# A change to a kernel

A Trainium2 kernel in raw Bass. Each change is traced through the code before it is run; then its result is given, and at the end why.

## The inputs

From the reference program:

~~~python
D_MODEL = 1024
BATCH = 1
SEQ = 256
DEPTH = 2
CHUNK = 64
Q_BLOCK = 128
ROPE_THETA = 10000.0
EPS = 1e-6
A_HEADS = 4
A_HEAD_DIM = 64
A_V_DIM = 2 * A_HEAD_DIM
B_HEADS = 8
B_KV_HEADS = 2
B_HEAD_DIM = 64
WINDOW = 128
WINDOW_CHUNKS = WINDOW // CHUNK
A_Q = A_HEADS * 2 * A_HEAD_DIM
A_K = A_HEADS * 2 * A_HEAD_DIM
A_V = A_HEADS * A_V_DIM
B_Q = B_HEADS * B_HEAD_DIM
B_K = B_KV_HEADS * B_HEAD_DIM
B_V = B_KV_HEADS * B_HEAD_DIM
L0_IN = A_Q + A_K + A_V + B_Q + B_K + B_V
L0_OUT = A_V + B_Q
L0_SPLIT = (A_Q, A_Q + A_K, A_Q + A_K + A_V, A_Q + A_K + A_V + B_Q,
            A_Q + A_K + A_V + B_Q + B_K)
C_HEADS = 16
C_Q_RANK = 256
C_KV_RANK = 128
C_NOPE = 64
C_ROPE = 32
C_V = 64
C_QK = C_NOPE + C_ROPE
C_IN = C_Q_RANK + C_KV_RANK + C_ROPE
C_OUT = C_HEADS * C_V
D_FF = 2816
N_EXPERTS = 8
TOP_K = 2
D_FF_EXPERT = 3584
kernel_name = "hybrid_diff_swa_mla_moe_trunk"
_drawn_inputs = setup_inputs
def setup_inputs(seed: int = 0) -> dict:
    key = jax.random.key(seed)
    ks = jax.random.split(key, 32)
    def w(k, shape, fan_in):
        return jax.random.normal(k, shape, jnp.float32) * fan_in ** -0.5
    def gain(k, n):
        return 1.0 + 0.05 * jax.random.normal(k, (n,), jnp.float32)
    return {
        "x": jax.random.normal(ks[0], (BATCH, SEQ, D_MODEL), jnp.float32),
        "l0_norm_attn": gain(ks[1], D_MODEL),
        "l0_w_in": w(ks[2], (D_MODEL, L0_IN), D_MODEL),
        "l0_a_q_norm": gain(ks[3], A_HEAD_DIM),
        "l0_a_k_norm": gain(ks[4], A_HEAD_DIM),
        "l0_a_lambda": 0.1 * jax.random.normal(ks[5], (4, A_HEAD_DIM), jnp.float32),
        "l0_a_subln": gain(ks[6], A_V_DIM),
        "l0_b_q_norm": gain(ks[7], B_HEAD_DIM),
        "l0_b_k_norm": gain(ks[8], B_HEAD_DIM),
        "l0_b_sinks": 0.5 * jax.random.normal(ks[9], (B_HEADS,), jnp.float32),
        "l0_w_out": w(ks[10], (L0_OUT, D_MODEL), L0_OUT),
        "l0_norm_ffn": gain(ks[11], D_MODEL),
        "l0_ffn_w_gu": w(ks[12], (D_MODEL, 2 * D_FF), D_MODEL),
        "l0_ffn_w_down": w(ks[13], (D_FF, D_MODEL), D_FF),
        "l1_norm_attn": gain(ks[14], D_MODEL),
        "l1_c_w_in": w(ks[15], (D_MODEL, C_IN), D_MODEL),
        "l1_c_q_lora_norm": gain(ks[16], C_Q_RANK),
        "l1_c_kv_lora_norm": gain(ks[17], C_KV_RANK),
        "l1_c_w_uq": w(ks[18], (C_Q_RANK, C_HEADS * C_QK), C_Q_RANK),
        "l1_c_w_ukv": w(ks[19], (C_KV_RANK, C_HEADS * (C_NOPE + C_V)), C_KV_RANK),
        "l1_c_q_norm": gain(ks[20], C_QK),
        "l1_c_k_norm": gain(ks[21], C_QK),
        "l1_c_w_out": w(ks[22], (C_OUT, D_MODEL), C_OUT),
        "l1_norm_ffn": gain(ks[23], D_MODEL),
        "l1_router": w(ks[24], (D_MODEL, N_EXPERTS), D_MODEL),
        "l1_exp_w_gu": w(ks[25], (N_EXPERTS, D_MODEL, 2 * D_FF_EXPERT), D_MODEL),
        "l1_exp_w_down": w(ks[26], (N_EXPERTS, D_FF_EXPERT, D_MODEL), D_FF_EXPERT),
    }
def setup_inputs(seed=0):
    import zlib
    import numpy as np
    out = dict(_drawn_inputs(seed))
    spreads = {}
    factors = {'l0_b_q_norm': 4.691,
     'l0_b_k_norm': 4.711,
     'l0_b_sinks': 8.0,
     'l1_c_q_lora_norm': 3.955,
     'l1_c_kv_lora_norm': 3.08,
     'l1_c_q_norm': 8.0,
     'l1_c_k_norm': 4.146}
    for name, (base, spread) in spreads.items():
        noise = np.random.default_rng([zlib.crc32(name.encode()), seed]).standard_normal(out[name].shape)
        drawn = base * np.exp(spread * noise) if base else spread * noise
        out[name] = __import__('jax').numpy.asarray(drawn.astype(out[name].dtype))
    for name, factor in factors.items():
        out[name] = (out[name] * factor).astype(out[name].dtype)
    return out
~~~

## The kernel

This version passes the check below. Parts that the changes do not touch are left out, as marked.

~~~python
import math
import numpy as np
import concourse.bass as bass
from concourse import mybir
from contextlib import ExitStack
P = 128
D = 1024
SEQ = 256
NT = SEQ // P
KC = D // P
CHUNK = 64
EPS = 1e-6
# ... lines 13 to 18 left out
C_HEADS, C_NOPE, C_ROPE, C_V = 16, 64, 32, 64
C_QK = C_NOPE + C_ROPE
# ... lines 21 to 23 left out
NE, FFE = 8, 3584
LAM_INIT = 0.8 - 0.6 * math.exp(-0.3 * 0)
NEG = -1.0e30
COLS = 512
RING = 6
# ... lines 29 to 54 left out
        for kind in ("ffn_g", "ffn_u"):
# ... lines 56 to 63 left out
GROUP = 32
SETS = 3
CHUNKS_DN = 4
def expert_order():
    order = [("gu", k, c) for k in range(2) for c in range(KC)]
    order += [("d", 0, m) for m in range(CHUNKS_DN)]
    order += [("gu", 2, c) for c in range(KC)]
    order += [("d", 1, m) for m in range(CHUNKS_DN)]
    order += [("gu", 3, c) for c in range(KC // 2)]
    order += [("d", 2, m) for m in range(CHUNKS_DN)]
    return order + [("d", 3, m) for m in range(CHUNKS_DN // 2)]
EXP = expert_order()
# ... lines 76 to 83 stand in the diff
GROUPS_AT = (3, 2, 3, 3, 2, 3, 3, 2)
RANK_AT = (4, 0, 1, 5, 2, 3, 6)
PASSES = 3
assert len(UQ) == SLOTS and NU % LOOP_HOMES == 0
assert min(GROUPS_AT[0], NG) * GROUP + (PASSES - 1) * CAP >= SEQ
assert SEQ * 2 // 5 <= 64 + (PASSES - 1) * CAP
def runs_of(quarters):
    runs = []
    for j, o in enumerate(quarters):
        if runs and runs[-1][1] + (j - runs[-1][0]) * COLS == o:
            runs[-1] = (runs[-1][0], runs[-1][1], j + 1)
        else:
            runs.append((j, o, j + 1))
    return runs
# ... lines 98 to 104 stand in the diff
GATHER_AT = {0: (1, 2), 1: (2, 4), 3: (4, 6), 5: (6, 8)}
GATHERS = {0: (0, 1)} | {i0: (i0, i1) for i0, i1 in GATHER_AT.values()}
def block_of(slot):
    b = max(b for b in range(len(BLOCK0) - 1) if BLOCK0[b] <= slot)
    return b, slot - BLOCK0[b]
def gather_banks(i0, i1):
    if i0 == 0:
        return 4, 5
    return (0, 1) if SLOT0[i1] - SLOT0[i0] <= 128 else (0, 1, 2, 7)
def gathered_through(i):
    return sum(len(gather_banks(*ij)) for i0, ij in GATHERS.items() if i0 <= i)
def gather_of(i):
    return max(i0 for i0 in GATHERS if i0 <= i)
def groups_before(p, i):
    if p == 0:
# ... lines 120 to 127 stand in the diff
        return 4 * sum(at < i for at in SCATTER_AT) + (4 if i > NE else 0)
    return 4 * len(SCATTER_AT) + 4 + 4 * (NE + 1) * (p - 1) + 4 * i
def loop_transfers(n):
    return NU // LOOP_HOMES, n // LOOP_HOMES + 1
STREAM = IN0 + OUT0 + FFN + IN1 + UKV + UQ + OUT1
# ... lines 133 to 140 left out
U0 = len(STREAM)
SLAB_HOMES = 15
RING_FIRST = 2
HOME_OF = [14] + [(U0 - RING + i) % RING for i in range(RING_FIRST)]
HOME_OF += range(SLAB_HOMES, SLAB_HOMES + LATE_HOMES)
HOME_OF += [(U0 - RING + i) % RING for i in range(RING_FIRST, RING)]
# ... lines 147 to 167 stand in the diff
    return PIECE if piece[0].startswith("ffn_d") else (piece[3] - piece[2]) * piece[4]
X_NORM0, X_MERGE0, X_NORM1 = 0, 4, 8
X_FFN = 12
X_NORM2 = X_FFN + NT * FFN_CHUNKS
X_LORA = X_NORM2 + 4
# ... lines 173 to 179 stand in the diff
def piece_halves(u):
    name, _, c0, c1, w = STREAM[u]
# ... lines 182 to 198 left out
def build(nc, A):
# ... lines 200 to 202 left out
    with ctx:
        def sb(name, shape, dt=f32):
            return ctx.enter_context(nc.sbuf_tensor(name, shape, dt))
        def sem(name):
            return ctx.enter_context(nc.semaphore(name))
        sb("slab", [P, 15 * PIECE])
        arena = sb("arena", [P, 17696])
# ... lines 210 to 248 left out
        def home(k):
            if k < SLAB_HOMES:
                return homes[:, k, :]
# ... lines 252 to 260 stand in the diff
        v1 = arena1[:, 3072:3072 + NT * 1024].rearrange("p (t n) -> p t n", t=NT)
        triu = arena1[:, 0:P]
# ... lines 263 to 270 left out
        onehot_gated = home(SLAB_HOMES + 1)[:, 0:NT * NE * CAP].rearrange("p (t e s) -> p t e s", t=NT, e=NE)
# ... lines 272 to 292 left out
        gate = arena3[:, 0:1536].rearrange("p (g n) -> p g n", g=NG)
# ... lines 294 to 309 left out
        PS = ctx.enter_context(nc.psum_tensor("PS", [P, 8, COLS], f32))
# ... lines 311 to 323 left out
        used = sem("pieces_used")
# ... lines 325 to 362 left out
        pv_done = sem("pv_done")
# ... lines 364 to 374 left out
        onehot_ready = sem("onehot_ready")
        scat_transposed = sem("scat_transposed")
        scat_ready = sem("scat_ready")
        gates_out = sem("gates_by_slot_out")
# ... lines 379 to 385 stand in the diff
        gate_ready = sem("gate_ready")
        half_silu = sem("half_silu")
# ... lines 388 to 397 left out
        order_ready = sem("order_ready")
# ... lines 399 to 406 left out
        def _(sp):
            def load(u, src, n):
                if u >= RING:
# ... lines 410 to 417 stand in the diff
                sp.dma_start(home(HOME_OF[q]), A["expert_tiles"][e, n]).then_inc(home_loaded[q], 16)
            for t in range(NT):
                sp.dma_start(x[:, t, :], A["x"][0, t * P:(t + 1) * P, :]).then_inc(x_loaded[t], 16)
            for u, piece in enumerate(STREAM):
                n = piece_floats(piece)
                load(u, A["dense_tiles"][u, :, 0:n], n)
            def first_free(m):
# ... lines 425 to 434 stand in the diff
                    sp.wait_ge(used, U0 - (U0 - 1 - (k - RING)) % SLOTS)
                else:
                    sp.wait_ge(used, U0)
            def expert_at(i):
                return sp.value_load(ids_i[0:1, i:i + 1], min_val=0, max_val=NE - 1)
            def main_pass():
                e = 0
                for i in range(NE):
                    if i:
                        if i == 1:
                            sp.wait_ge(order_ready, 1)
# ... lines 446 to 452 stand in the diff
                        fill(place(m), n, e)
            def more_pass(p):
                for i in range(NE):
                    e = expert_at(i) if i else 0
                    for n in range(NU):
                        m = i * NU + n
                        if m >= LOOP_HOMES:
                            sp.wait_ge(used, U0 + p * NE * NU + m - LOOP_HOMES + 1)
                        fill(LOOP_Q[m % LOOP_HOMES], n, e)
            def store(p):
                for q in range(4):
                    t, c = q % 2, slice(q // 2 * COLS, (q // 2 + 1) * COLS)
                    sp.wait_ge(scat_added, scatters_before(p + 1, 0) - 3 + q)
                    sp.dma_start(A["out"][0, t * P:(t + 1) * P, c], x[:, t, c]).then_inc(stored, 16)
            main_pass()
            sp.wait_ge(flag_ready, 1)
            most = sp.value_load(nmax_i[0:1, 0:1], min_val=0, max_val=SEQ)
            store(0)
            with sp.If(most > 0):
                for p in range(1, PASSES):
                    sp.wait_ge(stored, 64 * p)
                    more_pass(p)
                    store(p)
                sp.wait_ge(stored, 64 * PASSES)
            sp.wait_ge(stored, 64)
        @block.gpsimd
        def _(pool):
# ... lines 480 to 537 left out
            half = C_ROPE // 2
# ... lines 539 to 565 left out
        def _(a):
# ... lines 567 to 571 left out
            def split_piece(u, n):
                a.wait_ge(ring_loaded[u % RING], 16 * (u // RING + 1))
                if u >= SLOTS:
                    a.wait_ge(used, u - SLOTS + 1)
# ... lines 576 to 588 left out
            def after(u, task=None):
                if task is not None:
                    a.wait_ge(used, u + 1)
                    task()
                split_ahead(u)
            def split_bank(i, dst, src):
                a.wait_ge(transposed, i + 1)
                a.activation(dst, src, ACT.Copy).then_inc(hi_split, 1)
            def split_half(i, t, g, b):
                split_bank(i, hT_hi[:, 4 * g:4 * g + 4, t * P:(t + 1) * P], bank(b).rearrange("p (c n) -> p c n", c=4))
            def gained_half(t, g, b):
                a.wait_ge(transposed, X_NORM0 + 2 * g + t + 1)
                for c in range(4 * g, 4 * g + 4):
                    ins = a.activation(hT_hi[:, c, t * P:(t + 1) * P], bank(b)[:, (c % 4) * P:(c % 4 + 1) * P], ACT.Copy,
                                       scale=gains[:, c:c + 1])
# ... lines 604 to 756 left out
            for t in range(NT):
                if t == 0:
                    a.wait_ge(first_tile, F_IN1)
                else:
                    a.wait_ge(used, first(IN1) + len(IN1))
# ... lines 762 to 774 left out
            for t in range(NT):
# ... lines 776 to 778 left out
                else:
                    a.wait_ge(used, first(UKV) + 1)
                kb = k1[:, t, :].rearrange("p (s n) -> p s n", n=C_QK)
                o = R_OFF[R_LORA + t]
                for n in range(4):
                    src = bank(4 * t + n).rearrange("p (s n) -> p s n", n=C_NOPE + C_V)
                    a.activation(kb[:, 4 * n:4 * n + 4, 0:C_NOPE], src[:, :, 0:C_NOPE], ACT.Copy,
                                 scale=stat[:, o + 1:o + 2]).then_inc(k_ready, 1)
# ... lines 787 to 793 left out
            def query_copies(t):
# ... lines 795 to 797 left out
                else:
                    a.wait_ge(used, first(UQ) + len(UQ))
                o = R_OFF[R_LORA + t]
                for n in range(3):
                    a.activation(q1[t][:, n * COLS:(n + 1) * COLS], bank(4 * t + n), ACT.Copy,
                                 scale=stat[:, o:o + 1]).then_inc(q_evac, 1)
# ... lines 804 to 808 left out
            def last_values():
                vb = v1[:, 1, :].rearrange("p (s n) -> p s n", n=C_V)
                o = R_OFF[R_LORA + 1]
                for n in range(4):
                    src = bank(4 + n).rearrange("p (s n) -> p s n", n=C_NOPE + C_V)
                    ins = a.activation(vb[:, 4 * n:4 * n + 4, :], src[:, :, C_NOPE:], ACT.Copy,
                                       scale=stat[:, o + 1:o + 2])
# ... lines 816 to 841 left out
            for t in range(NT):
                o = R_OFF[R_NORM3 + t]
                a.wait_ge(rstd_ready, R_NORM3 + t + 1)
                a.activation(h[:, t, :], x[:, t, :], ACT.Copy, scale=stat[:, o:o + 1]).then_inc(h_ready, 1)
            a.wait_ge(router_step, 1)
            for t in range(NT):
                o = R_OFF[R_NORM3 + t]
                a.activation(rt[:, NE * t:NE * (t + 1)], rt[:, 16 + NE * t:16 + NE * (t + 1)], ACT.Exp,
                             scale=stat[:, o:o + 1]).then_inc(logit_exp, 1)
            def copy_tokens(i0):
                i0, i1 = GATHERS[i0]
                n, banks = SLOT0[i1] - SLOT0[i0], gather_banks(i0, i1)
                per_bank = KC // len(banks)
                xT = tokens_in[:, 0:KC * n].rearrange("p (c n) -> p c n", c=KC)
                for q, b in enumerate(banks):
                    a.wait_ge(gathered, gathered_through(i0) - len(banks) + q + 1)
                    for j in range(per_bank):
                        c = per_bank * q + j
                        a.activation(xT[:, c, :], bank(b)[:, j * n:(j + 1) * n], ACT.Copy,
                                     scale=gains[:, G_MOE + c:G_MOE + c + 1]).then_inc(xT_ready, 1)
            def copy_tokens_loop(p, i, e=None):
                xT = tokens_in[:, 0:KC * CAP].rearrange("p (c n) -> p c n", c=KC)
                for b in range(2):
                    a.wait_ge(gathered, per(gathered_through(NE) + 2 * (NE * (p - 1) + i) + b + 1, e, 2))
                    for j in range(4):
                        c = 4 * b + j
                        a.activation(xT[:, c, :], bank(b)[:, j * CAP:(j + 1) * CAP], ACT.Copy,
                                     scale=gains[:, G_MOE + c:G_MOE + c + 1]).then_inc(xT_ready, 1)
            def copy_scatters():
# ... lines 871 to 876 left out
                for t in range(NT):
                    o = 256 + P * t
                    a.activation(last_weights[t][0:64, :], bank(5)[0:64, o:o + P], ACT.Copy).then_inc(scat_ready, 1)
            def split_results(b):
                n = BLOCK0[b + 1] - BLOCK0[b]
                a.wait_ge(slot_gated, 2)
                a.activation(y_hi[0:n, :], y_blocks[b % 2][0:n, :], ACT.Copy, scale=slot_gates[0:n, b:b + 1])\
                    .then_inc(y_hi_ready, 1)
            def copy_scatters_loop(p):
                for b in range(4):
                    a.wait_ge(scat_transposed, 3 + 4 * (p - 1) + b + 1)
                    a.activation(scatT_all[0:CAP, 2 * b:2 * b + 2, :],
                                 bank(SCAT_BANKS[b])[0:CAP, :].rearrange("p (e n) -> p e n", e=2), ACT.Copy)\
# ... lines 890 to 895 stand in the diff
                    if g < ng - 1:
                        a.wait_ge(set_summed, per(sets_b + (ng - 1) * k + g + 1, e, 4 * (NG - 1)))
                    else:
                        a.wait_ge(used, per(ub + last + 1, e, NU))
                if p == 0 and i in SCATTER_AT:
                    a.wait_ge(y_ready, 2 * gb)
                    split_results(SCATTER_AT[i])
# ... lines 903 to 911 stand in the diff
                        a.wait_ge(scat_ready, SCATS + 4 * p)
                        a.activation(scatT[0:CAP, :], scatT_all[0:CAP, bass.ds(e, 1) if not isinstance(e, int) else
                                                                slice(e, e + 1), :]
# ... lines 915 to 924 stand in the diff
                elif p and not last:
                    copy_tokens_loop(p, i + 1, e)
                for g in range(ng):
                    if g < ng - 1:
                        a.wait_ge(y_summed, per(gb - NE * p - i + g + 1, e, NG - 1))
                    else:
                        a.wait_ge(used, per(ub + NU, e, NU))
                    a.activation(gate[64:P, g, :], PS[64:P, 3 + g, :], ACT.Copy).then_inc(y_odd, 1)
# ... lines 933 to 945 left out
        def _(v):
# ... lines 947 to 970 left out
            def after(u, task=None):
                if task is not None:
                    v.wait_ge(used, u + 1)
# ... lines 974 to 989 left out
            def mean_square(r, inv, cols=None):
                s = stat[:, R_OFF[r]:R_OFF[r] + R_COLS[r]]
                v.tensor_scalar(s, s, inv, EPS, ALU.mult, ALU.add).then_inc(ms_ready, 1)
# ... lines 993 to 1008 left out
            def attention(s0, kind, ahead, i0):
                def front(i):
# ... lines 1011 to 1015 left out
                    scale = q_scale[:, 1, t, 4 * j:4 * j + 4].rearrange("p (s m) -> p m s", s=2)
# ... lines 1017 to 1028 left out
                    else:
                        link(ins)
                        link(v.tensor_reduce(fields[:, 0], sc[:, :, :, 0:nk], AX.X, ALU.max))
                        v.tensor_tensor(fields[:, 1], fields[:, 0], scale, ALU.mult).then_inc(bias_ready, 1)
                def sink_of(k, j):
                    return sinks[:, k, :].rearrange("p (m s) -> p m s", m=2)[:, :, 2 * j - 4:2 * j - 2]
                def back(i):
# ... lines 1036 to 1040 left out
                    if kind == "C":
                        v.tensor_reduce(fields[:, 2], probs[:, i % 2, :, :, 0:nk].rearrange("p s m n -> p m s n"),
                                        AX.X, ALU.add).then_inc(probs_summed, 1)
# ... lines 1044 to 1049 left out
                    else:
# ... lines 1051 to 1056 left out
                        for s in range(2):
                            p0, p1 = probs[:, i % 2, s, 0, 0:nk], probs[:, i % 2, s, 1, 0:nk]
                            v.scalar_tensor_tensor(out=p0, in0=p1, scalar=sm[:, 28 + s:29 + s], in1=p0,
                                                   op0=ALU.mult, op1=ALU.add).then_inc(probs_ready, 1)
# ... lines 1061 to 1063 left out
                def final(t, g):
                    v.wait_ge(pv_done, s0 + 8 * t + 4 * g + 4)
# ... lines 1066 to 1268 left out
            half = C_ROPE // 2
            def key_sums(t):
# ... lines 1271 to 1275 left out
                v.tensor_scalar(s, s, k_rope[:, t, 64:65], 1.0 / C_QK, ALU.add, ALU.mult).then_inc(ms_ready, 1)
# ... lines 1277 to 1362 left out
            def add_scattered(n, b, e=None):
                v.wait_ge(scattered, per(n + 1, e, 4))
                xs = x[:, n % 2, n % 4 // 2 * COLS:(n % 4 // 2 + 1) * COLS]
                v.tensor_tensor(xs, xs, bank(b), ALU.add).then_inc(scat_added, 1)
            sorted_slot, sorted_gates = rt[:, 440:456], rt[:, 456:472]
            ranks, cnt, over, ids = rt[:, 472:479], rt[:, 480:488], rt[:, 488:496], rt[:, 496:504]
            def mark_slots(i0, i1, slots):
                n = GROUP * GROUPS_AT[i0]
                for t in range(NT):
                    v.tensor_tensor(packed[:, t, SLOT0[i0]:SLOT0[i1]].rearrange("p (e s) -> p e s", s=n),
                                    bc(iota[:, 0:n], 1, i1 - i0),
                                    bc(slots[:, 8 * t + i0:8 * t + i1], 2, n), ALU.is_equal)\
                        .then_inc(onehot_ready, 1)
            def gate_last_slots():
                for t in range(NT):
                    v.tensor_scalar(last_gated[:, t, :], packed[:, t, SLOT0[NE - 1]:SLOT0[NE]],
                                    sorted_gates[:, 8 * t + NE - 1:8 * t + NE], None, ALU.mult).then_inc(onehot_ready, 1)
            def gates_by_slot():
# ... lines 1381 to 1383 left out
                for r, b0, b1 in ((P, 0, last), (n, last, last + 1)):
                    by_expert = PS[0:r, 7, NE * b0:NE * b1].rearrange("p (b e) -> p b e", e=NE)
                    link(v.tensor_tensor(by_expert, by_expert, slot_of[0:r, b0:b1, :], ALU.mult))
                    v.tensor_reduce(slot_gates[0:r, b0:b1], by_expert, AX.X, ALU.add).then_inc(slot_gated, 1)
# ... lines 1388 to 1395 left out
            def mark_slots_loop(p):
                for t in range(NT):
                    v.tensor_tensor(onehot[:, t, :, :], bc(iota[:, 0:CAP], 1, NE),
                                    bc(sorted_slot[:, 8 * t:8 * t + NE], 2, CAP), ALU.is_equal)\
                        .then_inc(onehot_ready, 1)
                v.wait_ge(onehot_ready, MARKS + NT + 4 * (p - 1) + 2)
                for t in range(NT):
                    v.tensor_tensor(onehot_gated[:, t, :, :], onehot[:, t, 0:NE, :],
                                    bc(sorted_gates[:, 8 * t:8 * t + 8], 2, CAP), ALU.mult).then_inc(onehot_ready, 1)
# ... lines 1405 to 1426 left out
            v.tensor_copy(ids_i[0:1, 1:NE], ids[0:1, 1:NE]).then_inc(order_ready, 1)
# ... lines 1428 to 1436 left out
            link(v.tensor_reduce(rt[:, 52:54], gates3, AX.X, ALU.add))
            link(v.reciprocal(rt[:, 54:56], rt[:, 52:54]))
            link(v.tensor_tensor(gates3, gates3, bc(rt[:, 54:56], 2, NE), ALU.mult))
            link(v.tensor_copy(sorted_gates.rearrange("p (t e) -> p t e", t=NT)[:, :, 0:1], gates3[:, :, 0:1]))
# ... lines 1441 to 1467 stand in the diff
                def turned(k):
                    if p or i or k:
                        v.wait_ge(aT_ready, per(4 * gb + ng * k, e, 4 * NG))
# ... lines 1471 to 1502 stand in the diff
                    if 0 < g <= ng:
                        v.wait_ge(half_silu, per(hb + ng * SETS + g, e, 4 * NG))
# ... lines 1505 to 1511 stand in the diff
                        turn(SETS, g - 2, P)
                for n in range(2):
                    for g in range(ng):
                        if n == 0:
                            v.wait_ge(y_odd, per(gb + g + 1, e, NG))
                        b, o = (0, GROUP * g) if p else block_of(SLOT0[i] + GROUP * g)
                        r = GROUP * n
                        v.tensor_tensor(y_blocks[b % 2][o:o + GROUP, n * COLS:(n + 1) * COLS],
                                        gate[64 + r:64 + r + GROUP, g, :], PS[r:r + GROUP, 3 + g, :], ALU.add)\
# ... lines 1521 to 1528 left out
            with v.If(most > 0):
                for p in range(1, PASSES):
# ... lines 1531 to 1536 left out
                    else:
                        v.tensor_scalar(sorted_slot, sorted_slot, -float(CAP), None, ALU.add).then_inc(router_step, 1)
# ... lines 1539 to 1545 left out
        def _(pe):
# ... lines 1547 to 1564 left out
            def project(pieces, bank_of, ready):
                u0 = first(pieces)
                for i, (_, n, c0, c1, w) in enumerate(pieces):
# ... lines 1568 to 1570 left out
                    ins.then_inc(used, 1)
# ... lines 1572 to 1582 left out
            def attention(s0, kind, pieces, i0, between=None):
                m0, u0 = s0 // 4, first(pieces)
                def scores(i):
# ... lines 1586 to 1589 left out
                    for s in range(2):
                        p = 2 * (i % 4) + s
                        for m in range(2):
                            if kind == "AB":
                                r = slice(m * HD, (m + 1) * HD)
                                q = qkT0[r, p if p < 4 else 8 + p - 4, t * P:(t + 1) * P]
                                kk = qkT0[r, 4 + p if p < 4 else 12, 0:nk]
                            else:
                                q = qT1[0:C_QK, 2 * p + m, t * P:(t + 1) * P]
                                kk = kT1[0:C_QK, 2 * p + m, 0:nk]
# ... lines 1600 to 1616 left out
                def values(i):
# ... lines 1618 to 1621 left out
                    if i == 12:
                        pe.wait_ge(lo_split, i0 + 1)
# ... lines 1624 to 1640 left out
                    ins.then_inc(pv_done, 1)
# ... lines 1642 to 1671 left out
                pe.wait_ge(lo_split, i0 + 2)
# ... lines 1673 to 1709 left out
            def rest_of_out(pieces, i0, updated, banks):
                u0 = first(pieces)
                for i in range(2):
                    pe.wait_ge(lo_split, i0 + 3 + i)
                    piece_products(u0 + i, 1, bank(6)).then_inc(used, 1)
                piece_products(u0 + 2, 0, bank(1))
                piece_products(u0 + 2, 1, bank(7)).then_inc(used, 1)
                first_halves(updated, banks)
                piece_products(u0 + 3, 0, bank(1)).then_inc(first_tile, 1)
                piece_products(u0 + 3, 1, bank(7)).then_inc(used, 1)
# ... lines 1720 to 1730 left out
            for i, (name, k, c0, c1, w) in enumerate(FFN):
# ... lines 1732 to 1772 left out
                ins.then_inc(used, 1)
# ... lines 1774 to 1787 left out
            piece_products(u, 1, bank(5)[:, 0:C_IN]).then_inc(used, 1)
# ... lines 1789 to 1795 left out
            piece_products(u + 1, 1, bank(5)[:, 0:C_IN]).then_inc(used, 1)
            u = first(UKV)
            for t in range(NT):
# ... lines 1799 to 1809 left out
                ins.then_inc((first_tile, used)[t], 1)
            for t in range(NT):
                pe.wait_ge((v_copied, v_ready)[t], 1)
                for n in range(len(UQ)):
# ... lines 1814 to 1820 left out
                    if t:
                        ins.then_inc(used, 1)
# ... lines 1823 to 1883 left out
            def gather(i0):
                pe.wait_ge(h_ready, NT)
# ... lines 1886 to 1892 stand in the diff
                        for t in range(NT):
                            cc = per_bank * q + c
                            ins = pe.matmul(bank(b)[:, c * n:(c + 1) * n], h[:, t, cc * P:(cc + 1) * P],
                                            packed[:, t, SLOT0[i0]:SLOT0[i1]], start=t == 0, stop=t == NT - 1)
# ... lines 1897 to 1909 left out
            def scatter(weights, y, n, banks, halves=(0, 1)):
                for half in halves:
                    for t in range(NT):
                        pe.matmul(bank(banks[2 * half + t]), weights[t][0:n, :],
                                  y[0:n, half * COLS:(half + 1) * COLS], start=True, stop=True).then_inc(scattered, 1)
# ... lines 1915 to 1924 left out
            def transpose_scatters():
                pe.wait_ge(onehot_ready, MARKS + NT)
# ... lines 1927 to 1940 left out
            def transpose_scatters_loop(p):
                pe.wait_ge(onehot_ready, MARKS + NT + 4 * p)
# ... lines 1943 to 1948 left out
            def tokens_T(k, m, j, g):
                b = 2 * m + j
                return act_T[k % 2][:, g, GROUP * b:GROUP * (b + 1)]
# ... lines 1952 to 1957 stand in the diff
                    i0, i1 = GATHERS[gather_of(i)]
                    width, o = SLOT0[i1] - SLOT0[i0], SLOT0[i] - SLOT0[i0]
                xT = tokens_in[:, 0:KC * width].rearrange("p (c n) -> p c n", c=KC)
                for n, (kind, k, c) in enumerate(EXP):
                    if kind == "gu" and k == 0:
                        if p == 0 and i == 0:
                            pe.wait_ge(xT_ready, c + 1)
                        elif p == 0 and c == 0:
# ... lines 1966 to 1977 stand in the diff
                        pe.wait_ge(home_loaded[q], 16 * main_transfers(i * NU + n))
                    else:
                        q = LOOP_Q[n % LOOP_HOMES]
                        every, so_far = loop_transfers(n)
                        pe.wait_ge(home_loaded[q], per(16 * (MAIN_LANDED[q] + every * NE * (p - 1) + so_far), e, 16 * every))
                    k_home = HOME_OF[q]
# ... lines 1984 to 1990 stand in the diff
                                    before = 0 if p else min(g + 1, GROUPS_AT[i - 1]) - GROUPS_AT[i - 1]
                                else:
                                    before = None
                                if before is not None:
                                    pe.wait_ge(act_ready, per(ab + before, e, 4 * NG))
# ... lines 1996 to 2002 stand in the diff
                                ins.then_inc(set_summed, 1)
                        else:
                            if c == 0:
                                pe.wait_ge(aT_ready, per(4 * gb + ng * k + g + 1, e, 4 * NG))
                            end = n == NU - 1
                            for q in range(4):
                                ins = pe.matmul(PS[GROUP * q:GROUP * (q + 1), 3 + g, :], tokens_T(k, c, q // 2, g),
                                                quarter(k_home, q), start=k == 0 and c == 0, stop=end)
                            if end and g < ng - 1:
                                ins.then_inc(y_summed, 1)
                    ins.then_inc(used, 1)
                    if kind == "gu" and k == 0 and c == KC - 1:
                        if p:
                            pe.wait_ge(y_ready, per(p + 2 * gb, e, 2 * NG))
                            pe.wait_ge(scatT_ready, per(1 + NE * (p - 1), e, 1))
                            scatter([scatT[:, 0:P], scatT[:, P:2 * P]], y_exp, CAP, ADD_BANKS)
# ... lines 2019 to 2031 stand in the diff
                            gather_loop(e + 1)
            token_clock(3, 2)
            pe.wait_ge(onehot_ready, 2)
# ... lines 2035 to 2039 left out
            for half in range(2):
                pe.wait_ge(y_ready, 2 * groups_before(1, 0) - (0 if half else GROUPS_AT[-1]))
                scatter(last_weights, y_blocks[SPLIT_BLOCKS % 2], BLOCK0[-1] - BLOCK0[-2], LAST_BANKS, (half,))
            pe.wait_ge(flag_ready, 1)
            most = pe.value_load(nmax_i[0:1, 0:1], min_val=0, max_val=SEQ)
            with pe.If(most > 0):
                for p in range(1, PASSES):
                    pe.wait_ge(onehot_ready, MARKS + NT + 4 * (p - 1) + 2)
# ... lines 2048 to 2097 left out
    for n, (kind, k, c) in enumerate(EXP):
# ... lines 2099 to 2131 left out
~~~

## The check

Each version is built for the chip and then run in the instruction-level simulator with its race detector on. The run must end, and the outputs must be finite and agree with the reference within bounds. A version can fail by a data race, a semaphore race, a deadlock, NaN or inf, wrong values, a read of memory that it has not written, or a refusal by the build. The simulator fills memory that was never written with NaN and refuses most reads of bytes that still belong to an earlier tile.

## Change 1, to the kernel above

~~~diff
--- before.py
+++ after.py
@@ -76,8 +76,9 @@
 NU = len(EXP)
 HOMES = 18
 LATE_HOMES = 3
-ONCE = ((0, COLS, 3104, 3616), (4224, 4896, 5408, 5920), (6432, 6944, 7456, 7968))
-FIRST = HOMES + len(ONCE)
+EARLY = ((3104, 3616, 5472, 5984), (768, 16928, 4288, 4960))
+EARLY_USES = 4
+PLACES = HOMES + len(EARLY)
 LOOP_HOMES = 14
 NG = 3
 CAP = NG * GROUP
@@ -98,7 +99,8 @@
 SLOT0 = [GROUP * sum(GROUPS_AT[:i]) for i in range(NE + 1)]
 RUNS = ((0, 1), (1, 2), (2, 4), (4, 5), (5, 7), (7, 8))
 BLOCK0 = (0, 128, 256, 384, 512, 608, SLOT0[NE])
-SCATTER_AT = {2: 0, 3: 1, 5: 2, 6: 3, 7: 4}
+SCATTER_AT = {3: 0, 4: 1, 5: 2, 6: 3, 7: 4}
+TURN_AT = 2
 MARKS = NT * len(RUNS)
 SPLIT_BLOCKS = len(BLOCK0) - 2
 SCATS = SPLIT_BLOCKS + NT
@@ -120,8 +122,9 @@
         return sum(GROUPS_AT[:i])
     return sum(GROUPS_AT) + NG * (NE * (p - 1) + i)
 GU_BANKS = ((0, 1, 2), (6, 0, 1), (0, 1, 2), (0, 1, 2))
-def bank_user(k, g, ng):
-    uses = [(kk, gg) for kk in range(k) for gg in range(ng) if GU_BANKS[kk][gg] == GU_BANKS[k][g]]
+GU_BANKS0 = ((0, 1, 2), (6, 7, 0), (0, 1, 2), (0, 1, 2))
+def bank_user(banks, k, g, ng):
+    uses = [(kk, gg) for kk in range(k) for gg in range(ng) if banks[kk][gg] == banks[k][g]]
     return uses[-1] if uses else None
 def scatters_before(p, i):
     if p == 0:
@@ -147,21 +150,25 @@
 for _i in range(SLOTS):
     HOME_OF += [RING + (U0 - SLOTS + _i) % SLOTS, RING + SLOTS + (U0 - SLOTS + _i) % SLOTS]
 HOME_OF += [12, 13]
-ONCE_HOME = SLAB_HOMES + LATE_HOMES
-HOME_OF.insert(1 + RING_FIRST, ONCE_HOME + 2)
-for _i in range(2):
-    HOME_OF.insert(1 + RING_FIRST + 1 + LATE_HOMES + 2 + _i, ONCE_HOME + _i)
-assert len(HOME_OF) == FIRST and len(set(HOME_OF)) == FIRST
-KEPT = [m for m in range(FIRST) if HOME_OF[m] < ONCE_HOME]
+EARLY_HOME = SLAB_HOMES + LATE_HOMES
+for _i in range(len(EARLY)):
+    HOME_OF.insert(1 + RING_FIRST + LATE_HOMES + 2 + _i, EARLY_HOME + _i)
+assert len(HOME_OF) == PLACES and len(set(HOME_OF)) == PLACES
+KEPT = [q for q in range(PLACES) if HOME_OF[q] < EARLY_HOME]
+ALL_ROUNDS = EARLY_USES * PLACES
+LAST_EARLY = ALL_ROUNDS - PLACES + max(q for q in range(PLACES) if HOME_OF[q] >= EARLY_HOME)
 def place(m):
-    return m if m < FIRST else KEPT[(m - FIRST) % HOMES]
+    return m % PLACES if m < ALL_ROUNDS else KEPT[(m - ALL_ROUNDS) % HOMES]
 def freed_by(m):
-    return KEPT[m - FIRST] if m < FIRST + HOMES else m - HOMES
+    if m < ALL_ROUNDS:
+        return m - PLACES
+    return ALL_ROUNDS - PLACES + KEPT[m - ALL_ROUNDS] if m < ALL_ROUNDS + HOMES else m - HOMES
 def main_transfers(m):
-    if m < FIRST:
-        return len(runs_of(ONCE[HOME_OF[m] - ONCE_HOME])) if HOME_OF[m] >= ONCE_HOME else 1
-    return 2 + (m - FIRST) // HOMES
-LOOP_Q = [q for q in range(FIRST) if HOME_OF[q] < SLAB_HOMES][:LOOP_HOMES]
+    if m < ALL_ROUNDS:
+        k = HOME_OF[m % PLACES]
+        return (m // PLACES + 1) * (len(runs_of(EARLY[k - EARLY_HOME])) if k >= EARLY_HOME else 1)
+    return EARLY_USES + 1 + (m - ALL_ROUNDS) // HOMES
+LOOP_Q = [q for q in range(PLACES) if HOME_OF[q] < SLAB_HOMES][:LOOP_HOMES]
 def first(pieces):
     return STREAM.index(pieces[0])
 def piece_floats(piece):
@@ -173,7 +180,7 @@
 X_MERGE1 = X_LORA + 2
 X_NORM3 = X_MERGE1 + 4
 X_ACT = NT * FFN_CHUNKS
-MAIN_LANDED = [main_transfers(max(m for m in range(NE * NU) if place(m) == q)) for q in range(FIRST)]
+MAIN_LANDED = [main_transfers(max(m for m in range(NE * NU) if place(m) == q)) for q in range(PLACES)]
 F_OUT0, F_UP, F_FFN, F_IN1, F_UKV, F_UQ, F_OUT1 = 1, 2, 3, 6, 7, 8, 9
 GAIN_AT = {"ffn_g": KC, "ffn_u": KC, "w_in1": 2 * KC, "w_uq": 4 * KC, "w_ukv": 4 * KC + 2}
 G_MOE, N_GAINS = 3 * KC, 4 * KC + 3
@@ -252,9 +259,9 @@
             o = 2048 + (k - SLAB_HOMES) * PIECE
             return arena2[:, o:o + PIECE]
         def quarter(k, j):
-            if k < ONCE_HOME:
+            if k < EARLY_HOME:
                 return home(k)[:, j * COLS:(j + 1) * COLS]
-            o = ONCE[k - ONCE_HOME][j]
+            o = EARLY[k - EARLY_HOME][j]
             return arena[:, o:o + COLS]
         z = arena1[:, 0:NT * L0_IN].rearrange("p (t n) -> p t n", t=NT)
         k1 = arena1[:, 0:NT * 1536].rearrange("p (t n) -> p t n", t=NT)
@@ -379,7 +386,7 @@
         slot_gated = sem("gates_by_slot")
         y_hi_ready = sem("y_hi_ready")
         y_lo_ready = sem("y_lo_ready")
-        home_loaded = [sem(f"home_loaded{i}") for i in range(FIRST)]
+        home_loaded = [sem(f"home_loaded{i}") for i in range(PLACES)]
         set_summed = sem("set_summed")
         odd_copied = sem("odd_copied")
         set3_added = sem("set3_added")
@@ -410,8 +417,8 @@
                     sp.wait_ge(lo_ready, 2 * (u - RING + 1))
                 sp.dma_start(ring[:, u % RING, 0:n], src).then_inc(ring_loaded[u % RING], 16)
             def fill(q, n, e):
-                if HOME_OF[q] >= ONCE_HOME:
-                    for j0, o, j1 in runs_of(ONCE[HOME_OF[q] - ONCE_HOME]):
+                if HOME_OF[q] >= EARLY_HOME:
+                    for j0, o, j1 in runs_of(EARLY[HOME_OF[q] - EARLY_HOME]):
                         sp.dma_start(arena[:, o:o + (j1 - j0) * COLS],
                                      A["expert_tiles"][e, n, :, j0 * COLS:j1 * COLS]).then_inc(home_loaded[q], 16)
                     return
@@ -425,10 +432,10 @@
                 k = HOME_OF[m]
                 if m == 0:
                     sp.wait_ge(used, first(FFN) + len(FFN))
-                elif k >= ONCE_HOME + 2 or SLAB_HOMES <= k < ONCE_HOME:
+                elif k >= EARLY_HOME:
+                    sp.wait_ge(pv_done, 32)
+                elif k >= SLAB_HOMES:
                     sp.wait_ge(scored, 16)
-                elif k >= ONCE_HOME:
-                    sp.wait_ge(pv_done, 32)
                 elif k < RING:
                     sp.wait_ge(lo_ready, 2 * (U0 - (U0 - 1 - k) % RING))
                 elif k < RING + 2 * SLOTS:
@@ -446,7 +453,7 @@
                         e = expert_at(i)
                     for n in range(NU):
                         m = i * NU + n
-                        if m < FIRST:
+                        if m < PLACES:
                             first_free(m)
                         else:
                             sp.wait_ge(used, U0 + freed_by(m) + 1)
@@ -890,6 +897,7 @@
                         .then_inc(scat_ready, 1)
             def expert(p, i, e, ng, last):
                 ub = U0 + (NE * p + i) * NU
+                gu_banks = GU_BANKS if p or i else GU_BANKS0
                 gb = groups_before(p, i)
                 sets_b = 4 * (gb - NE * p - i)
                 def set_done(k, g, last):
@@ -903,9 +911,9 @@
                 for k in range(SETS):
                     for g in range(ng):
                         set_done(k, g, EXP.index(("gu", k, KC - 1)))
-                        a.activation(gate[0:64, g, :], PS[0:64, GU_BANKS[k][g], :], ACT.Tanh, scale=0.5)\
+                        a.activation(gate[0:64, g, :], PS[0:64, gu_banks[k][g], :], ACT.Tanh, scale=0.5)\
                             .then_inc(gate_ready, 1)
-                    if k == 0 and p == 0 and i == 1:
+                    if k == 0 and p == 0 and i == TURN_AT:
                         copy_scatters()
                     if k == 0 and p:
                         a.wait_ge(scattered, per(scatters_before(p, i) + 4, e, 4))
@@ -915,10 +923,10 @@
                                      .rearrange("p e n -> p (e n)"), ACT.Copy).then_inc(scatT_ready, 1)
                 for g in range(ng):
                     set_done(SETS, g, EXP.index(("gu", SETS, KC // 2 - 1)))
-                    a.activation(gate[0:64, g, :], PS[64:P, GU_BANKS[SETS][g], :], ACT.Copy).then_inc(odd_copied, 1)
+                    a.activation(gate[0:64, g, :], PS[64:P, gu_banks[SETS][g], :], ACT.Copy).then_inc(odd_copied, 1)
                 for g in range(ng):
                     a.wait_ge(set3_added, per(gb + g + 1, e, NG))
-                    a.activation(PS[0:GROUP, GU_BANKS[SETS][g], :], gate[0:GROUP, g, :], ACT.Tanh, scale=0.5)\
+                    a.activation(PS[0:GROUP, gu_banks[SETS][g], :], gate[0:GROUP, g, :], ACT.Tanh, scale=0.5)\
                         .then_inc(gate_ready, 1)
                 if p == 0 and i in GATHER_AT:
                     copy_tokens(i + 1)
@@ -1441,27 +1449,29 @@
             for t in range(NT):
                 pick(sorted_slot[:, 8 * t + 1:8 * t + NE], slot[:, 8 * t + 1:8 * t + NE])
                 pick(sorted_gates[:, 8 * t + 1:8 * t + NE], gates[:, 8 * t + 1:8 * t + NE])
+            mark_slots(*RUNS[1], sorted_slot)
             def mark_later_slots():
-                v.wait_ge(used, U0 + max(m for m in range(FIRST) if HOME_OF[m] >= ONCE_HOME) + 1)
-                for run in RUNS[1:]:
+                v.wait_ge(used, U0 + LAST_EARLY + 1)
+                for run in RUNS[2:]:
                     mark_slots(*run, sorted_slot)
                 v.wait_ge(onehot_ready, MARKS)
                 gate_last_slots()
-            def silu_first(k, g):
+            def silu_first(gu_banks, k, g):
                 for j in range(2):
                     c = slice(256 * j, 256 * (j + 1))
                     ins = v.scalar_tensor_tensor(out=act_exp[64 * j:64 * (j + 1), g, :], in0=gate[0:64, g, c], scalar=1.0,
-                                                 in1=PS[0:64, GU_BANKS[k][g], c], op0=ALU.add, op1=ALU.mult)
+                                                 in1=PS[0:64, gu_banks[k][g], c], op0=ALU.add, op1=ALU.mult)
                 ins.then_inc(half_silu, 1)
-            def silu_second(k, g):
+            def silu_second(gu_banks, k, g):
                 for j in range(2):
                     half, c = act_exp[64 * j:64 * (j + 1), g, :], slice(256 * j, 256 * (j + 1))
-                    ins = v.scalar_tensor_tensor(out=half, in0=half, scalar=0.5, in1=PS[64:P, GU_BANKS[k][g], c],
+                    ins = v.scalar_tensor_tensor(out=half, in0=half, scalar=0.5, in1=PS[64:P, gu_banks[k][g], c],
                                                  op0=ALU.mult, op1=ALU.mult)
                 ins.then_inc(act_ready, 1)
             def expert(p, i, e, ng):
                 gb = groups_before(p, i)
                 hb, ab = 4 * gb, X_ACT + 4 * gb
+                gu_banks = GU_BANKS if p or i else GU_BANKS0
                 def turn(k, g, n):
                     v.wait_ge(act_ready, per(ab + ng * k + g + 1, e, 4 * NG))
                     v.transpose(act_T[k % 2][:, g, 0:n], act_exp[:, g, 0:n]).then_inc(aT_ready, 1)
@@ -1471,32 +1481,32 @@
                 if p == 0 and i in SCATTER_AT:
                     split_results(SCATTER_AT[i], list(SCATTER_AT).index(i))
                 for k in range(SETS):
-                    if k == 1 and p == 0 and i == 1:
+                    if k == 1 and p == 0 and i == TURN_AT:
                         gates_by_slot()
-                    if k == 1 and p == 0 and i == 0:
-                        mark_later_slots()
                     turned(k)
                     for g in range(ng + 2):
                         if g < ng:
                             v.wait_ge(gate_ready, per(hb + ng * k + g + 1, e, 4 * NG))
-                            silu_first(k, g)
+                            silu_first(gu_banks, k, g)
                         if 0 < g <= ng:
                             v.wait_ge(half_silu, per(hb + ng * k + g, e, 4 * NG))
-                            silu_second(k, g - 1)
+                            silu_second(gu_banks, k, g - 1)
                         if g > 1:
                             turn(k, g - 2, 256)
                     if k == 0 and (p or i in SCATTER_AT):
                         for q in range(4):
                             add_scattered(scatters_before(p, i) + q, ADD_BANKS[q], e)
+                if p == 0 and i == 1:
+                    mark_later_slots()
                 for g in range(ng):
                     v.wait_ge(odd_copied, per(gb + g + 1, e, NG))
-                    v.tensor_tensor(gate[0:64, g, :], gate[0:64, g, :], PS[0:64, GU_BANKS[SETS][g], :], ALU.add)\
+                    v.tensor_tensor(gate[0:64, g, :], gate[0:64, g, :], PS[0:64, gu_banks[SETS][g], :], ALU.add)\
                         .then_inc(set3_added, 1)
                 turned(SETS)
                 for g in range(ng + 2):
                     if g < ng:
                         v.wait_ge(gate_ready, per(hb + ng * SETS + g + 1, e, 4 * NG))
-                        b = GU_BANKS[SETS][g]
+                        b = gu_banks[SETS][g]
                         v.scalar_tensor_tensor(out=PS[GROUP:64, b, :], in0=PS[0:GROUP, b, :], scalar=1.0,
                                                in1=gate[0:GROUP, g, :], op0=ALU.add, op1=ALU.mult)\
                             .then_inc(half_silu, 1)
@@ -1505,7 +1515,7 @@
                         for j in range(4):
                             c = slice(P * j, P * (j + 1))
                             ins = v.scalar_tensor_tensor(out=act_exp[GROUP * j:GROUP * (j + 1), g - 1, 0:P],
-                                                         in0=PS[GROUP:64, GU_BANKS[SETS][g - 1], c], scalar=0.5,
+                                                         in0=PS[GROUP:64, gu_banks[SETS][g - 1], c], scalar=0.5,
                                                          in1=gate[GROUP:64, g - 1, c], op0=ALU.mult, op1=ALU.mult)
                         ins.then_inc(act_ready, 1)
                     if g > 1:
@@ -1886,7 +1896,7 @@
                 i0, i1 = GATHERS[i0]
                 n, banks = SLOT0[i1] - SLOT0[i0], gather_banks(i0, i1)
                 per_bank = KC // len(banks)
-                if 7 in banks:
+                if 7 in banks and i0 > TURN_AT:
                     pe.wait_ge(slot_gated, 2)
                 for q, b in enumerate(banks):
                     for c in range(per_bank):
@@ -1952,6 +1962,7 @@
             def expert(p, i, e, ng, last):
                 gb, sb_ = groups_before(p, i), scatters_before(p, i)
                 ab = X_ACT + 4 * gb
+                gu_banks = GU_BANKS if p or i else GU_BANKS0
                 if p:
                     width, o = CAP, 0
                 else:
@@ -1966,12 +1977,14 @@
                             pe.wait_ge(xT_ready, KC * sum(i0 <= i for i0 in GATHERS))
                         elif c == 0:
                             pe.wait_ge(xT_ready, per(KC * (len(GATHERS) + NE * (p - 1) + i + 1), e, KC))
+                    if kind == "gu" and k == 1 and c == 0 and p == 0 and i == 0:
+                        pe.wait_ge(order_ready, 1)
                     if kind == "d" and c == 0:
                         if k == 0 and p:
                             pe.wait_ge(scat_added, per(sb_ + 4, e, 4))
                         elif k == 0 and i in SCATTER_AT:
                             pe.wait_ge(scat_added, sb_ + 4)
-                        elif k == 0 and i == 1:
+                        elif k == 0 and i == TURN_AT:
                             pe.wait_ge(scat_ready, SCATS)
                     if p == 0:
                         q = place(i * NU + n)
@@ -1984,7 +1997,7 @@
                     for g in range(ng):
                         if kind == "gu":
                             if c == 0:
-                                user = bank_user(k, g, ng)
+                                user = bank_user(gu_banks, k, g, ng)
                                 if user:
                                     before = ng * user[0] + user[1] + 1
                                 elif k == 0 and (p or i):
@@ -1996,7 +2009,7 @@
                             end = c == (KC if k < SETS else KC // 2) - 1
                             for q in range(4):
                                 cc = c if k < SETS else 2 * c + q // 2
-                                ins = pe.matmul(PS[GROUP * q:GROUP * (q + 1), GU_BANKS[k][g], :],
+                                ins = pe.matmul(PS[GROUP * q:GROUP * (q + 1), gu_banks[k][g], :],
                                                 xT[:, cc, o + g * GROUP:o + (g + 1) * GROUP], quarter(k_home, q),
                                                 start=c == 0, stop=end)
                             if end and g < ng - 1:
@@ -2019,13 +2032,13 @@
                         elif i in SCATTER_AT:
                             pe.wait_ge(y_lo_ready, list(SCATTER_AT).index(i) + 1)
                             scatter_split(SCATTER_AT[i], ADD_BANKS)
-                        elif i == 1:
+                        elif i == TURN_AT:
                             pe.wait_ge(y_ready, 2 * gb)
                             transpose_scatters()
                     if kind == "d" and k == SETS - 1 and c == CHUNKS_DN - 2:
                         if p == 0 and i in GATHER_AT:
                             pe.wait_ge(act_ready, ab + ng * (SETS + 1))
-                            pe.wait_ge(onehot_ready, MARKS)
+                            pe.wait_ge(onehot_ready, MARKS if i else 2 * NT)
                             gather(i + 1)
                         elif p and not last:
                             pe.wait_ge(act_ready, per(ab + ng * (SETS + 1), e, 4 * NG))
~~~

### Trace

1. The diff, hunk by hunk.
   - Constants: three single-use homes become two `EARLY` homes, used four times each.
   - `SCATTER_AT` shifts and `TURN_AT = 2` is new.
   - `GU_BANKS0` and a `bank_user` argument are added; bank 7 becomes a gate/up bank in expert 0.
   - `HOME_OF`, `place`, `freed_by`, `main_transfers`, `LOOP_Q`, `MAIN_LANDED` and `quarter` are rewritten; `home_loaded` has 20 semaphores.
   - SP: `fill`, `first_free` and the first-use test change.
   - ScalarE: bank table, and `copy_scatters` moves to expert 2.
   - VectorE: run 1 is marked at once; later runs and `gates_by_slot` move.
   - TensorE: the gather's bank 7 wait, an `order_ready` wait, `TURN_AT` and the gather's `onehot_ready` value change.

2. Home arithmetic. `EXP` holds 16+4+8+4+4+4+2 = 42 entries, so NU = 42. The base `HOME_OF` is 1+2+3+4+6+2 = 18 with SLOTS = 3 (three query pieces). The inserts land at indices 8 and 9, giving 20 distinct entries, so the assert holds. `ALL_ROUNDS` = 80 and `LAST_EARLY` = 60+9 = 69.

3. Do place and release agree? m = 20 gives place 0, freed by 0. m = 28 gives place 8, freed by 8. m = 79 is freed by 59, both place 19. m = 80 gives KEPT[0] = 0, freed by 60. m = 88 gives KEPT[8] = 10, freed by 70, whose place is 10. m = 97 gives 19, freed by 79. m = 98 gives KEPT[0], freed by 80. The last, m = 335, is freed by 317, with the same place. This closes.

4. Transfer counts. `runs_of((3104, 3616, 5472, 5984))` gives two runs. For (768, 16928, 4288, 4960), 4288+512 = 4800 is not 4960, so there are four. Place 8 expects 32, 64, 96, 128; place 9 expects 64, 128, 192, 256. `fill` issues exactly those increments. A refill waits for `used` of the previous occupant, whose matmul waited for the full previous count, so increments of two rounds never mix. Kept places read 4 at m = 60..79 and 5 at m = 80: continuous. `MAIN_LANDED` counts the early places' runs but `LOOP_Q` omits them.

5. Bounds: 16928+512 = 17440, within 17696. The six runs do not overlap: 768..1280, 3104..4128, 4288..4800, 4960..5472, 5472..6496, 16928..17440.

6. Does run 1 of `packed` now collide with an early home? SLOT0 is 0, 96, 160, 256, 352, 416, 512, 608, 672. The old gaps (4128..4224 and up to 4896) and the new gaps (4128..4288 and 4800..4960) both fit a `packed` base at 4128 with 672 columns per tile. Columns 0:160 are then exactly the two gaps. The base itself stands in left-out lines, but both sets of constants agree with it. Run 1 writes 4224..4288 and 4896..4960, outside both homes.

7. Later runs occupy 4288..4800 and 4960..5472. `mark_later_slots` waits for U0+70, after m = 69 = 42+27, which is `("gu", 2, 7)` of expert 1. It stands after VectorE's loop over sets 0 to 2 there, which already needs that set, so no cycle. Expert 1's gather is at n = 38, m = 80, and waits `MARKS` = 12: 2+2 earlier plus four runs of 2. Expert 0's gather waits 2*NT = 4, met by runs 0 and 1 in VectorE order. Closed.

8. Does `mark_slots(*RUNS[1], sorted_slot)` read `sorted_slot` too early? VectorE's drain does not make a same-engine read after write safe, per the Trainium skill's VectorE page. The last slot pick is followed by a gates pick. `pick`'s body is left out; whether it has a linked step inside cannot be read. The printed neighbours use `link` before each dependent operation, and no printed line shows an unlinked one.

9. Expert 0's banks with ng = 3. Set 0: 0, 1, 2. Set 1: 6, 7, 0. `bank_user` gives None, None, (0,0), hence act count 1 for bank 0. Set 2: bank 0 last used by (1,2), count 6; bank 1 by (0,1), count 2; bank 2 by (0,2), count 3. Set 3 follows set 2: 7, 8, 9. ScalarE and VectorE take the same `gu_banks`, in both silu helpers and set 3.

10. Who guards bank 7 at (1,1)? TensorE waits `order_ready` 1 before set 1. VectorE increments it before its first silu, and the printed TensorE expert loop contains no rank work that VectorE would await, so no deadlock. A VectorE read of bank 7 after the ids copy would lie in left-out lines; the printed ones work on `rt`.

11. Gather(2) uses banks 0, 1, 2, 7 (n = 192). The condition `i0 > TURN_AT` drops the `slot_gated` wait for i0 = 2. Is bank 7 free? Expert 0's use is covered by `act_ready` of all expert 1 groups. `gates_by_slot` comes later, in expert 2, and expert 2 starts with `xT_ready` for all gathered copies, so ScalarE has read bank 7 before `transpose_scatters`. Gather(4) at expert 3 has 4 > 2 and keeps the wait. Dropping none would have deadlocked gather(2), since the gate work needs expert 2.

12. Turning in expert 2 has three groups, where expert 1 had two. `y_ready` 2*gb clears banks 3 to 5 before the transposes. `scat_ready` SCATS holds the first down matmul. The three transposed banks are partly left out; bank 5 is printed. Set 1 then uses 6, 0, 1. Pass scatters sit in the same place with ng = 3. No printed collision.

13. Result blocks. Block 0 (0..128) is complete after expert 1, split at 3, before expert 3 writes block 2 into the same buffer. Block 1 (128..256) is complete after 2, split at 4; expert 4's second group, slot 384, enters block 3 in that buffer at its end. Blocks 2, 3, 4 are complete after 4, 5, 6 and split at 5, 6, 7. Still five scatters, so `scatters_before` and the index-based counts hold. Gates exist from expert 2.

14. Longer life of early homes. They now live until m = 69. Scatter copies (expert 2), later marks and gather(2)'s copy (after m = 80) all follow. The owners of 768..1280, 5472..6496 and 16928..17440 and of the result buffers are in left-out lines. First fill waits `pv_done` 32, which covers the printed `v1` columns 3072..5120. The moved events and narrowed offsets match this longer life.

15. Forecast: no printed line yields a fault. The riskiest new access is the early marking beside live weight homes, closed by the offsets leaving columns 0:160 free. Remaining risk is an unseen owner of an early range, or bank 7 being read after `order_ready`, either of which would be a race. A pass is expected.

Verdict before the run: it passes the check (chance of passing: 75 in 100).

### Result

The version failed with a data race.

~~~text
RaceCondition: Single-core race (core 0)
WRITE(arena) without proper synchronization with prior op READ(arena) which is DVE instruction #543, but this WRITE is only synchronized with DVE instructions through #542.
Prior Instruction I-8636 : DVE TensorScalarPtr wait:S[gate_ready]>=3 out=[dt.float32@arena_set+16672:[[17696, 64], [1, 256]]] in=[dt.float32@arena_set+15648:[[17696, 64], [1, 256]], 1, dt.float32@PS_set+1024:[[4096, 64], [1, 256]]] op0=AluOpType.add reverse0=False op1=AluOpType.mult reverse1=False apply_transpose=False is_tensor_scalar_addr=False is_scalar_tensor_tensor=True is_tensor_tensor_scan=False negate_second_output=False 
Current Instruction I-6920 : ACT Activation wait:S[pieces_used]>=75 out=[dt.float32@arena_set+15648:[[17696, 64], [1, 512]]] in=[dt.float32@PS_set:[[4096, 64], [1, 512]], 0, 0.5, 0] func=ActivationFunctionType.Tanh  update:S[gate_ready]++1
~~~

## Trying a fix

The current write is ScalarE's Tanh from bank 0 into arena 15648, waiting for `pieces_used` 75 = U0 + 16 with U0 = 59: expert 0, set 1, group 2. The prior read is VectorE's `silu_first(gu_banks, 0, 2)`, which waits for `gate_ready` 3 and reads the same `gate` group. Moving set 1 from (6, 0, 1) to (6, 7, 0) set it off. Bank 1's old user (0, 1) made TensorE wait for two `act_ready` counts; the second follows `silu_first(0, 2)` on VectorE. Bank 0's user (0, 0) asks for one, ending at #542, just before that read at #543. A repair must order the overwrite after the read. Waiting on ScalarE keeps the early matmuls. Groups 0 and 1 are read before #542; sets 2 and 3 wait for the whole preceding set.

~~~diff
--- before.py
+++ after.py
@@ -911,4 +911,6 @@
                 for k in range(SETS):
                     for g in range(ng):
+                        if p == 0 and i == 0 and k == 1 and g == ng - 1:
+                            a.wait_ge(half_silu, ng)
                         set_done(k, g, EXP.index(("gu", k, KC - 1)))
                         a.activation(gate[0:64, g, :], PS[0:64, gu_banks[k][g], :], ACT.Tanh, scale=0.5)\
~~~

The third `half_silu` increment sits on the second half of `silu_first(0, 2)`, so both reads of `gate` group 2 precede the overwrite. VectorE needs only `gate_ready` 3 for it, already issued by ScalarE, so no cycle arises. Later `half_silu` increments follow the three counted ones in VectorE order. The first fault hid everything after expert 0's set 1: the turning in expert 2 and unseen owners of early homes remain the risk. A pass is likelier than not. Chance of passing: 77 in 100.

The patched version passed the check.

The run confirms that `a.wait_ge(half_silu, ng)` removes the race and that the check finds no second fault; the patched version was not run on a chip. It cures: the wait orders the overwrite after both reads. The change's banks stay; given up is only the overlap of group 2's Tanh with the `gate` reads that it would overwrite, which is the race itself. A second `act_ready` count on TensorE would serve too, holding matmuls. "VectorE needs only `gate_ready` 3" omits its own `half_silu` 1, which closes no cycle.

## Why change 1 failed

The rule is that a buffer reused by another engine needs each overwrite ordered after the last read of the old bytes, by the writer's own wait or through the waits of other engines. ScalarE has none of its own for `gate`: its `set_done` waits only for TensorE. Before the change the protection came in passing, through TensorE's bank wait at `c == 0`, which covered the read only because VectorE runs `silu_first` one group ahead of `silu_second`, which posts `act_ready`. The Trainium skill's architecture page calls unsynchronised access by parallel engines a real hazard; a chip is exposed too, though whether the timing would hit is not run.

The trace in hindsight. Step 9's counts are right, but it stopped short. It reached the deciding number, "`bank_user` gives None, None, (0,0), hence act count 1 for bank 0", and closed it as a question of PSUM banks only. It did not ask what those waits left uncovered in `gate[0:64, g, :]`, which every set reuses.

The printed `for g in range(ng + 2)` loop was enough to see it: `silu_first` of group 2 stands between the two `silu_second` calls that post counts 1 and 2. Groups 0 and 1 stay covered, since TensorE passes the count 1 wait at `c == 0` of set 1, before the last matmuls of any set 1 sum, on which ScalarE waits.

Step 15 is the false step: its "no printed line yields a fault", its ranking of early marking as the riskiest access, its account of the remaining risk and its expected pass fall with this. The home arithmetic in steps 2 to 4 recounts correctly, and step 10's `order_ready` wait orders only work before the first silu. The patched version passed with the early homes, the marking and the turning as the change placed them.

To carry over. When a change lowers or removes a wait, as here by moving matmul outputs to other PSUM banks, list every other buffer that this wait ordered in passing, here the SBUF `gate` slot reused by each set, and recount it per group.
